# A change to a kernel

A Trainium2 kernel in raw Bass. Each change is traced through the code before it is run; then its result is given, and at the end why.

## The inputs

From the reference program:

~~~python
D_MODEL = 1024
BATCH = 1
SEQ = 256
DEPTH = 1
POOL_WIDTH = D_MODEL // 2
POOL_WINDOWS = (2, 4, 8, 16)
POOL_GROUPS = len(POOL_WINDOWS)
POOL_GC = POOL_WIDTH // POOL_GROUPS
HEAD_DIM = 64
ATTN_HEADS = (D_MODEL // 2) // HEAD_DIM
ATTN_WIDTH = ATTN_HEADS * HEAD_DIM
MOBA_BLOCK = 256
MOBA_TOPK = 3
QUERY_CHUNK = 64
ROPE_THETA = 500000.0
ROT_DIM = HEAD_DIM // 4
N_BRANCH = 2
IN_WIDTH = 2 * POOL_WIDTH + 4 * ATTN_WIDTH + N_BRANCH * D_MODEL
EPS = 1e-6
DEPTH_2 = 2
CHUNK = 64
Q_BLOCK = 128
N_HEADS_SB = 8
N_HEADS_DIFF = 4
N_HEADS_CHUNK = D_MODEL // HEAD_DIM
D_SB = N_HEADS_SB * HEAD_DIM
D_DIFF = N_HEADS_DIFF * 2 * HEAD_DIM
D_MIX = D_SB + D_DIFF
D_IN_EVEN = 3 * D_SB + 3 * D_DIFF
ROT_DIM_2 = HEAD_DIM // 4
LEFT_CHUNKS = 8
BAND = (LEFT_CHUNKS + 1) * CHUNK
REL_CLIP = 128
N_REL = 2 * REL_CLIP + 1
D_FF_DENSE = 2816
N_EXPERTS = 8
TOP_K = 2
D_FF_EXPERT = 3584
RMS_EPS = 1e-6
N_EVEN = (DEPTH_2 + 1) // 2
N_ODD = DEPTH_2 // 2
F32 = jnp.float32
DEPTH_3 = 2
def setup_inputs(seed=0):
    out = dict(first_inputs(seed))
    for name, value in second_inputs(seed + 1).items():
        if name != "x":
            out[name + "_2"] = value
    for name, value in third_inputs(seed + 2).items():
        if name != "x":
            out[name + "_3"] = value
    return out
def setup_inputs(seed=0):
    import zlib
    import numpy as np
    out = dict(_drawn_inputs(seed))
    spreads = {}
    factors = {'b_ada': 2.69,
     'ev_q_norm_2': 3.016,
     'od_attn_norm_2': 2.671,
     'od_q_norm_2': 3.609,
     'od_k_norm_2': 3.009,
     'nsa_pe_k_3': 64.0,
     'nsa_pe_v_3': 4.875,
     'norm_g_3': 3.029,
     'nsa_w_ck1_3': 4.294,
     'nsa_w_ck2_3': 4.076}
    for name, (base, spread) in spreads.items():
        noise = np.random.default_rng([zlib.crc32(name.encode()), seed]).standard_normal(out[name].shape)
        drawn = base * np.exp(spread * noise) if base else spread * noise
        out[name] = jnp.asarray(drawn.astype(out[name].dtype))
    for name, factor in factors.items():
        out[name] = (out[name] * factor).astype(out[name].dtype)
    return out
~~~

## The kernel

This version passes the check below. Parts that the changes do not touch are left out, as marked.

~~~python
from contextlib import ExitStack
import numpy as np
import concourse.bass as bass
from concourse import mybir
F32 = mybir.dt.float32
F32R = mybir.dt.float32r
BF16 = mybir.dt.bfloat16
I32 = mybir.dt.int32
ALU = mybir.AluOpType
ACT = mybir.ActivationFunctionType
AX = mybir.AxisListType
S = 256
TT = S // 128
D = 1024
KD = D // 128
# ... lines 16 to 29 left out
CPAD = 32
# ... lines 31 to 44 left out
SM = {}
# ... lines 46 to 63 left out
    end = (np.arange(128) % CPAD) * 16 + 31
# ... lines 65 to 83 left out
def build(nc, t):
    ctx = ExitStack()
    with ctx:
# ... lines 87 to 91 left out
        XTH = sb("XTH", [128, KD, S], F32R)
        XTL = sb("XTL", [128, KD, S], F32R)
        HTH = sb("HTH", [128, 4, S], F32R)
        HTL = sb("HTL", [128, 4, S], F32R)
        P = sb("P", [128, TT, 5120])
        QT = sb("QT", [128, 8, S])
        KT = sb("KT", [128, 8, S])
        O = sb("O", [128, TT, D])
# ... lines 100 to 105 left out
        half = sb("half", [128, 2])
# ... lines 107 to 122 left out
        bank = [ctx.enter_context(nc.psum_tensor(f"bank{b}", [128, 512], F32)) for b in range(8)]
        E = [scr[:, 384 * i:384 * i + 384] for i in range(3)]
        E_KEYS, E_COLS = KT[:, 4:6, :].rearrange("p a s -> p (a s)")[:, 0:384], P[:, 0, 512:896]
        PT = [scr[:, 1152:1536], scr[:, 1536:1920]]
# ... lines 127 to 141 left out
        def kcols(w, c0, n, k0=0, nk=KD):
# ... lines 143 to 186 left out
        c_out2 = rows_of(w["ev_w_out_2"], 0, KD)
        ff = [(512 * i, min(512, F_DENSE - 512 * i)) for i in range(-(-F_DENSE // 512))]
        NF = len(ff)
        c_gate, c_up, c_down = [None] * NF, [None] * NF, [None] * NF
        for f, (c0, n) in enumerate(ff):
# ... lines 192 to 239 left out
        consumed = sem("consumed")
# ... lines 241 to 244 left out
        def beyond(n, count):
            end = n + 1
# ... lines 247 to 261 left out
        dve_chain = sem("dve_chain")
        act_chain = sem("act_chain")
        turn_ready, turn_act, turn_dve = sem("turn_ready"), sem("turn_act"), sem("turn_dve")
        proj_act = sem("proj_act")
# ... lines 266 to 272 stand in the diff
                self.items, self.n, self.split = items, -(-len(items) // 2), split
                self.b, self.ba, self.bd = base["turn"], base["turn_act"], base["turn_dve"]
                self.na = self.n if split else (self.n + 1) // 2
                self.nd = self.n if split else self.n // 2
                base["turn"] += self.n
                base["turn_act"] += self.na
                base["turn_dve"] += self.nd
            def pe(self, pe, ready=lambda i: None, first=0, end=None):
                for i in range(first, self.n if end is None else end):
                    ready(i)
                    if i >= 4 and self.split:
                        pe.wait_ge(turn_dve, self.bd + i - 3)
                    elif i >= 4:
                        pe.wait_ge(turn_dve if i % 2 else turn_act, (self.bd if i % 2 else self.ba) + (i - 4) // 2 + 1)
                    for j, (src, _, _) in enumerate(self.items[2 * i:2 * i + 2]):
                        for tt in range(TT):
                            last = nc.tensor.transpose(self.at(i)[:, j * S + tt * 128:j * S + tt * 128 + 128],
                                                       src(tt), ident[:, :])
                    last.then_inc(turn_ready, 1)
            def act(self, act, first=0, end=None):
                for i in range(first, self.n if end is None else end, 1 if self.split else 2):
# ... lines 294 to 297 left out
                    last.then_inc(turn_act, 1)
            def dve(self, dve, first=0, end=None):
                for i in range(first if self.split else 1, self.n if end is None else end, 1 if self.split else 2):
                    if self.split:
                        dve.wait_ge(turn_act, self.ba + i + 1)
                    else:
                        dve.wait_ge(turn_ready, self.b + i + 1)
                    for j, (_, dest, scale) in enumerate(self.items[2 * i:2 * i + 2]):
                        src = self.at(i)[:, j * S:j * S + S]
                        if self.split:
                            last = nc.vector.scalar_tensor_tensor(out=dest[1], in0=src, scalar=1.0 if scale is None else scale,
                                                                  in1=dest[0].bitcast(F32), op0=ALU.mult, op1=ALU.subtract)
                        elif scale is None:
                            last = nc.vector.tensor_copy(dest, src)
                        else:
                            last = nc.vector.tensor_scalar(dest, src, scale, None, ALU.mult)
                    last.then_inc(turn_dve, 1)
            def at(self, i):
                return bank[self.banks[i % len(self.banks)]]
            def wait(self, eng):
                eng.wait_ge(turn_act, self.ba + self.na)
                if self.nd:
# ... lines 320 to 325 stand in the diff
                self.n = len(self.groups)
                self.b, self.ba, self.bd = base["turn"], base["turn_act"], base["turn_dve"]
                self.na, self.nd = (self.n + 1) // 2, self.n // 2
                base["turn"] += self.n
                base["turn_act"] += self.na
                base["turn_dve"] += self.nd
            def pe(self, pe, first=0, end=None):
                for i in range(first, self.n if end is None else end):
                    key, srcs, _, _ = self.groups[i]
                    if i >= 4:
                        pe.wait_ge(turn_dve if i % 2 else turn_act, (self.bd if i % 2 else self.ba) + (i - 4) // 2 + 1)
                    for j, src in enumerate(srcs):
                        for tt in range(TT):
                            at_ = j * S + (1 - tt if key else tt) * 128
                            last = nc.tensor.transpose(bank[4 + i % 4][:, at_:at_ + 128], src(tt), ident[:, :])
                    last.then_inc(turn_ready, 1)
            def act(self, act, first=0, end=None):
                for i in range(first, self.n if end is None else end, 2):
# ... lines 344 to 346 left out
                    nc.scalar.activation(dest, src, ACT.Copy, scale=how).then_inc(turn_act, 1)
            def dve(self, dve, first=0, end=None):
                for i in range(first + 1, self.n if end is None else end, 2):
                    key, _, dest, how = self.groups[i]
                    src = bank[4 + i % 4][:, :]
                    dve.wait_ge(turn_ready, self.b + i + 1)
                    nc.vector.tensor_scalar(dest, src, how, None, ALU.mult).then_inc(turn_dve, 1)
            def wait(self, eng):
                eng.wait_ge(turn_act, self.ba + self.na)
                eng.wait_ge(turn_dve, self.bd + self.nd)
            def wait_queries(self, eng):
                eng.wait_ge(turn_act, self.ba + 2)
                eng.wait_ge(turn_dve, self.bd + 2)
        def three(out, x, wt, k, start, stop, check=False):
# ... lines 361 to 363 left out
        class Project:
# ... lines 365 to 371 left out
            def pe(self, pe, operand, beside={}, late=None):
                by_parts = self.by_parts
                steps = [(c, part) for part in range(2) for c in range(by_parts)]
                steps += [(c, part) for c in range(by_parts, len(self.jobs)) for part in range(len(self.jobs[c][0]))]
                for c, part in steps:
                    chunks, width, _, _ = self.jobs[c]
                    if part == 0 and c in beside:
                        beside[c]()
                    if part == 0 and c >= max(2, by_parts):
                        pe.wait_ge(proj_act, self.ba + c - 1)
                    n, k0, nk = chunks[part]
                    if (c, part) in beside:
                        beside[c, part]()
                    wt = take(pe, n)
                    if c == self.narrow:
                        self.columns(pe, wt)
                        continue
                    order = [(tt, k) for tt in range(TT) for k in range(nk)]
                    if c == 0:
                        order = [(tt, k) for k in range(nk) for tt in range(TT)]
                    for tt, k in order:
                        if (c, part, tt) in beside and k == 0:
                            beside[c, part, tt]()
                        if late and c == 0 and tt == 0 and k0 + k == 2:
                            late()
                        if c == 0 and tt == 0:
                            operand.wait_tiles(pe, k0 + k + 1)
                        last = three(self.out(c, tt)[:, 0:width], self.lhs(k0 + k, tt), wt, k,
                                     k0 + k == 0, k0 + k == KD - 1, check=True)
                    last.then_inc(consumed, 1)
            def columns(self, pe, wt):
# ... lines 403 to 407 left out
                last.then_inc(consumed, 1)
# ... lines 409 to 418 left out
            def narrow_act(self, act, n):
# ... lines 420 to 424 left out
                last.then_inc(proj_act, 1)
            def act(self, act, beside={}, during={}):
                for c, (chunks, width, dest, func) in enumerate(self.jobs):
# ... lines 428 to 431 left out
                    if c == self.narrow:
                        nc.scalar.activation(self.tall, bank[2 * c % 4][0:width, 0:S], ACT.Copy).then_inc(tall_set, 1)
                    else:
# ... lines 435 to 438 left out
                        last.then_inc(proj_act, 1)
                    if c in beside:
                        beside[c]()
            def dve(self, dve, beside={}, during={}):
                for c, (chunks, _, _, _) in enumerate(self.jobs):
                    split_until(dve, beyond(chunks[-1][0], SPLIT - 1))
                    if c in during:
                        during[c]()
                    if c in beside:
                        dve.wait_ge(proj_act, self.ba + c + 1)
                        beside[c]()
            def wait(self, eng):
                eng.wait_ge(proj_act, self.ba + len(self.jobs))
        class OutProduct:
            def __init__(self, chunks, lhs, outs=None, part_ps=None):
# ... lines 454 to 460 stand in the diff
                        late()
                    if operand:
                        operand.wait_tiles(pe, k0 + nk - (0 if operand.n > 2 else self.chunks[0][1]))
                    wt = take(pe, n)
                    closing = closes and n == self.chunks[-1][0]
                    order = [(k, half, tt) for k in range(nk) for tt in range(TT) for half in range(2)]
                    if closing:
# ... lines 468 to 473 stand in the diff
                        if late and late_k and n == self.chunks[1][0] and (k, half, tt) == (late_k, 0, 0):
                            late()
                        if closing and k == 0 and PARTS.index((half, tt)) in between:
                            between[PARTS.index((half, tt))]()
                        cut = [x[:, :, half * 512:half * 512 + 512] for x in wt]
                        last = three(self.outs(half, tt)[:, :], self.lhs(k0 + k, tt), cut, k,
                                     first and k0 + k == 0, last_ and k0 + k == total - 1, check=True)
                        if closing and k == nk - 1 and (half, tt) != PARTS[-1]:
                            last.then_inc(self.part_ps, 1)
                    last.then_inc(consumed, 1)
            def early_splits(self, eng):
                split_until(eng, beyond(self.chunks[-1][0], SPLIT - 2))
            def splits(self, eng):
                split_until(eng, beyond(self.chunks[-1][0], SPLIT - 1))
            def wait(self, eng):
                used(eng, self.chunks[-1][0])
        class Attention:
            def __init__(self, units, dv, bias, finish, pe_mask=None, bias_ready=None, fourth=E_COLS, spare_ready=None):
                self.spare_ready = spare_ready
                self.units, self.dv, self.bias, self.finish = units, dv, bias, finish
# ... lines 494 to 501 stand in the diff
            def scores(self, pe, p):
                pair_ = (2 * p, 2 * p + 1)
# ... lines 504 to 507 left out
                if self.pe_mask:
                    for i in pair_:
                        nc.tensor.matmul(self.score_bank(i)[:, 0:384], identb[:, :], self.pe_mask[:, :], start=True, stop=False,
                                         skip_group_check=True)
                for t0, (a, n) in enumerate(((0, 128), (128, 256))):
                    for i in pair_:
                        q, k, _ = self.units[i]
                        last = nc.tensor.matmul(self.score_bank(i)[:, a:a + n], q[:, a:a + 128], k[:, 128 - 128 * t0:256],
                                                start=not self.pe_mask, stop=True, skip_group_check=True)
# ... lines 517 to 532 stand in the diff
                nc.tensor.matmul(bank[g % 2 * 2][:, o], p[:, 0:128], v(0), start=True, stop=True,
                                 skip_group_check=True)
                nc.tensor.matmul(bank[g % 2 * 2 + 1][:, o], p[:, 128:256], v(1), start=True, stop=False,
# ... lines 536 to 542 stand in the diff
                        self.scores(pe, p)
                    for a in range(2):
                        if 1 <= p <= N:
# ... lines 546 to 555 stand in the diff
                    act.wait_ge(maxed, self.u + i + 1)
                    if uu == 0 and g >= 2:
                        act.wait_ge(grouped, self.g + g - 1)
                    for t0, (a, n) in enumerate(((0, 128), (128, 256))):
                        e = self.E[i % 4][:, a:a + n]
# ... lines 561 to 566 stand in the diff
                dve.wait_ge(scored, self.u + i + 1)
                if i >= 4:
                    dve.wait_ge(turned, self.u + i - 3)
# ... lines 570 to 575 left out
            def copy(self, dve, j):
                dve.wait_ge(turned, self.u + j + 1)
                if j >= 2:
                    dve.wait_ge(valued, self.u + j - 1)
                nc.vector.tensor_copy(PT[j % 2], bank[6 + j % 2][:, 0:384]).then_inc(copied, 1)
            def dve(self, dve, early=None, gate=None):
                N, G = len(self.units) // 2, self.G
# ... lines 583 to 588 stand in the diff
                for p in range(N + 3):
                    for a in range(2):
                        if p < N:
                            self.highest(dve, 2 * p + a)
# ... lines 593 to 599 stand in the diff
                    if p in due:
                        g, tiles_ = due[p]
                        if 0 in tiles_:
                            dve.wait_ge(valued, self.u + (g + 1) * G)
                            link(dve, nc.vector.reciprocal(rr[:, :, 0:G], rs[:, g % 2, :, 0:G]))
                        self.finish(dve, g, tiles_)
            def wait(self, eng):
                eng.wait_ge(grouped, self.g + len(self.units) // self.G)
# ... lines 608 to 619 left out
        def head(h, first=0, key=None):
# ... lines 621 to 628 left out
        xt = lambda kt, tt: (XTH[:, kt, tt * 128:tt * 128 + 128], XTL[:, kt, tt * 128:tt * 128 + 128])
# ... lines 630 to 632 left out
        x_ready, squared, x_half, y_half, x_done, o_copied, out_ps = (
            sem("norm_" + x) for x in ("x", "squared", "half", "y_half", "done", "copied", "out_ps"))
# ... lines 635 to 646 left out
        C = vec[:, VEC_ROWS["c"][0]:VEC_ROWS["c"][0] + 8]
# ... lines 648 to 662 left out
        TA1 = Transposes([(lambda tt, k=k: O[:, tt, k * 128:k * 128 + 128], xt_dest(4 + k), None) for k in range(4)],
                         split=True)
        gated1 = sem("gated1")
        AUP1 = OutProduct(c_aup, lambda kt, tt: xt(4 + kt, tt), lambda half, tt: bank[4 + 2 * half + tt], up_ps)
        merged = sem("merged")
        TM1 = Transposes([(lambda tt, k=k: P[:, tt, 3072 + k * 128:3200 + k * 128], xt_dest(k), None) for k in range(8)],
                         split=True)
        OUT1 = OutProduct(c_out1, xt)
        gfin_in, gfin2_in = sem("gfin_in"), sem("gfin2_in")
        GAIN = KT[:, 4:8, :].rearrange("p k s -> p (k s)")
# ... lines 673 to 683 stand in the diff
                    last = nc.vector.tensor_tensor(O[:, tt, g * 512:g * 512 + 512].rearrange("p (u d) -> p u d", d=DH),
                                                   get().bank_of(g, tt), per_head(tt, 8, DH), ALU.mult)
                if 1 in tiles_:
                    last.then_inc(grouped, 1)
# ... lines 688 to 692 left out
        def masked(i, t0):
# ... lines 694 to 712 left out
        def diff_finish(dve, g, tiles_):
# ... lines 714 to 721 left out
            last.then_inc(grouped, 1)
            dve.wait_ge(grouped, A2.g + g + 1)
# ... lines 724 to 730 left out
                    last = nc.vector.tensor_copy(O[:, tt, 0:512], bank[tt][:, :])
                last.then_inc(st_done, 1)
        A2 = Attention([(*head(u, first=4), values(2560 + 128 * (u // 2), 128)) for u in range(8)], 128,
# ... lines 734 to 740 stand in the diff
        ht = lambda kt, tt: (HTH[:, kt, tt * 128:tt * 128 + 128], HTL[:, kt, tt * 128:tt * 128 + 128])
        DOWN = [OutProduct(c_down[f], ht) for f in range(NF)]
        HID = P[:, 0, 0:2048].rearrange("p (f t n) -> p f t n", f=2, t=TT)
# ... lines 744 to 747 left out
        T4 = Transposes(normed(("od_attn", 0), X), split=True)
        P4 = Project([(c_in3[i], 512, pcol(512 * i, 512), ACT.Copy) for i in range(6)], xt, scale=0)
# ... lines 750 to 755 left out
        A4 = Attention([(*head(h), values(2048 + 64 * h, 64)) for h in range(16)], 64, rel_bias,
                       plain_finish(lambda: A4), bias_ready=rel_ready)
        TO4, OUT4 = halves_out(c_out3)
# ... lines 759 to 767 left out
        at_ = [0]
# ... lines 769 to 825 left out
        def c_bias(i, t0):
            at_ = (4096 if i < 8 else 1024) + 256 * (i % 4)
            return P[:, (i % 8) // 4, at_ + 128 * (1 - t0):at_ + 256]
        def gate_half(dve, signal, half_):
            o = O[:, :, half_ * 512:half_ * 512 + 512]
            nc.vector.tensor_tensor(o, o, P[:, :, 3072 + half_ * 512:3584 + half_ * 512], ALU.mult).then_inc(signal, 1)
        def c_ready(dve, i):
            if i % 8 == 0:
# ... lines 834 to 840 stand in the diff
        TO6, OUT6 = halves_out(c_out4)
        T7 = Transposes(normed(("norm3", 8), X), split=True)
        P7 = Project([(c_in5[i], 512, pcol(in5_order[i], 512), ACT.Copy) for i in range(5)]
                     + [(c_g5, 48, pcol(2560, 48), ACT.Sigmoid)]
                     + [(c_z5[i], 512, pcol(3072 + 512 * i, 512), ACT.Silu) for i in range(2)], xt, scale=0,
# ... lines 846 to 861 left out
        KCT = scr[:, 1152:1408].rearrange("p (g a c) -> p g a c", g=4, a=2)
        VCB = scr[:, 1408:1664]
# ... lines 864 to 870 stand in the diff
                    dve.wait_ge(w_added, 2 * (g - 1))
                link(dve, nc.vector.tensor_tensor(rr[:, :, :], rr[:, :, :], gates, ALU.mult))
            for tt in tiles_:
                nc.vector.tensor_tensor(weighted(g, tt).rearrange("p (u d) -> p u d", d=DH), A7.bank_of(g, tt),
                                        per_head(tt, 8, DH), ALU.mult).then_inc(w_made, 1)
            if 1 in tiles_:
                dve.wait_ge(w_made, 2 * g + 2)
                dve.sem_inc(grouped, 1)
        def weighted(g, tt):
            return P[:, tt, 4096 + 512 * (g % 2):4608 + 512 * (g % 2)]
        w_made, w_added = sem("w_made"), sem("w_added")
# ... lines 882 to 892 stand in the diff
        out_set, out_sent = sem("out_set"), sem("out_sent")
        counts = {"dve": 0, "act": 0, "pool": 0}
# ... lines 895 to 907 left out
        def reach(eng, signal, count, n, per_tile=MOE_CHUNKS):
            eng.wait_ge(signal, moe_tiles[eng.engine] * per_tile + count if after_moe(n) else count)
# ... lines 910 to 913 left out
        def accumulate(dve, n):
            kind, h, k0, nk = ada[n]
            acc = ADA_GATE if kind == "gate" else ADA_SUM[kind, h]
            last_ = kind != "gate" and k0 + nk == (4 if (kind, h) == ("shift", 1) else KD)
            for k in range(nk):
                wk, ck = slot_ap(n, *stream[n][1:])[:, k, :], C[:, k0 + k:k0 + k + 1]
# ... lines 920 to 930 left out
        def split_hi(act, n, nk, width):
            wh = parts(n, nk, width)[0]
            nc.scalar.activation(wh, slot_ap(n, nk, width), ACT.Copy).then_inc(hi_made, 1)
# ... lines 934 to 936 left out
        def split_until(eng, end):
            start = next_split.get(eng.engine, 0)
            limit = len(stream) if eng.engine in moe_tiles else N0
            for n in range(start, min(end, limit)):
# ... lines 941 to 947 left out
                elif n in beside_sum:
                    eng.sem_inc(lo_made, 1)
                elif n in ada:
                    eng.wait_ge(landed[n % RING], 16 * (n // RING + 1))
# ... lines 952 to 973 left out
        def scaled(eng, kind="root"):
            eng.wait_ge(ms_ready, counts[kind])
# ... lines 976 to 982 left out
        def square(act, tt, src, col0=0, to=1):
# ... lines 984 to 1001 left out
        def add_to_x(dve, seam, last_part, T, before=lambda: None, beside=lambda: None, outs=lambda half, tt: bank[2 * tt + half]):
# ... lines 1003 to 1188 left out
        def _(pool):
# ... lines 1190 to 1306 left out
            for h0 in (0, 8):
                if h0:
                    TQ6.wait(pool)
                for j in range(2):
# ... lines 1311 to 1317 stand in the diff
            pool.wait_ge(q_o, 2)
            for g in range(4):
                for tt in range(TT):
# ... lines 1321 to 1328 stand in the diff
            act.dma_start(O[0:NVEC_IN, 1, 0:128], t["vec"]).then_inc(vec_in, 16)
            act.dma_start(LATE[0:24, :], t["b_ada"].rearrange("a (r p) -> (a r) p", p=128)).then_inc(late_in, 16)
            act.dma_start(LATE[24:32, :], t["g_norm"].rearrange("a (r p) -> (a r) p", p=128)).then_inc(late_in, 16)
# ... lines 1332 to 1334 left out
            for tt in range(TT):
                nc.scalar.activation(XN[:, tt, :], X[:, tt, :], ACT.Copy, scale=stat[:, tt:tt + 1]).then_inc(xn_set, 1)
# ... lines 1337 to 1339 left out
            def x_columns(i):
# ... lines 1341 to 1346 left out
                last.then_inc(turn_act, 1)
# ... lines 1348 to 1373 left out
            for half_ in range(2):
                nc.scalar.activation(GATE[:, 512 * half_:512 * half_ + 512], bank[half_][:, :], ACT.Copy).then_inc(gate_set, 1)
# ... lines 1376 to 1586 left out
        def _(dve):
# ... lines 1588 to 2024 left out
            for tt in range(TT):
                dve.wait_ge(q_v, tt + 1)
                ov = O[:, tt, :].rearrange("p (g r d) -> p r g d", g=4, r=4)
                for b in range(2):
                    for r in range(2):
# ... lines 2030 to 2036 stand in the diff
            split_until(dve, c_out5[2][0] + 1)
            TO7[1].dve(dve)
            OUT7[0].splits(dve)
            OUT7[1].early_splits(dve)
# ... lines 2041 to 2048 left out
            for i, (half, tt) in enumerate(PARTS):
                if i < 3:
                    dve.wait_ge(out_ps, 3 * 6 + i + 1)
                else:
                    OUT7[1].wait(dve)
                at_h = slice(half * 512, half * 512 + 512)
                nc.vector.tensor_tensor(X[:, tt, at_h], OUT7[1].outs(half, tt)[:, :], X[:, tt, at_h], ALU.add).then_inc(x_half, 1)
# ... lines 2056 to 2058 left out
                nc.vector.tensor_tensor(O[:, tt, at_h], X[:, tt, at_h], GAIN[:, at_h], ALU.mult).then_inc(y_half, 1)
# ... lines 2060 to 2067 left out
        def _(pe):
# ... lines 2069 to 2072 left out
            def idle_products(b, n):
                for _ in range(n):
                    nc.tensor.matmul(bank[b][:, 0:384], identb[:, :], mask_past[:, :], start=True, stop=True,
                                     skip_group_check=True)
# ... lines 2077 to 2101 left out
            def heads1():
                pe.wait_ge(roped, 1)
                pe.wait_ge(proj_act, P1.ba + 3)
                TQ1.pe(pe)
            def differences():
                pe.wait_ge(band_in, 32)
                pe.wait_ge(proj_act, P1.ba + 4)
                TQ1.wait(pe)
                for g in range(4):
                    out = bank[4 + g // 2][:, 256 * (g % 2):256 * (g % 2) + 256]
                    nc.tensor.matmul(out, P[:, 0, g * 128:g * 128 + 128], BAND[:, g, 0:256], start=True, stop=False,
                                     skip_group_check=True)
# ... lines 2114 to 2150 left out
            def stick_scores(heads):
                for i0 in heads[::2]:
                    for i in (i0, i0 + 1):
                        nc.tensor.matmul(ST_BANK[i][:, 0:384], identb[:, :], mask_past[:, :], start=True, stop=False,
                                         skip_group_check=True)
                    for a in (0, 1):
                        for i in (i0, i0 + 1):
# ... lines 2158 to 2160 left out
                            else:
                                nc.tensor.matmul(z[:, 256:384], k[:, 0:128], q[:, 128:256], start=False, stop=True,
                                                 skip_group_check=True).then_inc(st_z, 1)
            def first_sticks():
                TS2.wait(pe)
                stick_scores(range(4))
                pe.wait_ge(proj_act, P2.ba + 5)
                stick_scores(range(4, 6))
            P2.pe(pe, T2, {(4, 1): heads2, 5: first_sticks}, late_tiles(pe, 0, T2))
            def stick_weights(heads):
                for i in heads:
# ... lines 2172 to 2174 left out
                    nc.tensor.matmul(r[:, 128:256], neg_ones[:, :], e[:, 256:384], start=False, stop=True,
                                     skip_group_check=True)
                    nc.tensor.matmul(r[:, 256:384], neg_tri[:, :], e[:, 256:384], start=False, stop=True,
                                     skip_group_check=True).then_inc(st_r, 1)
            def stick_values(heads):
                for j in heads:
# ... lines 2181 to 2185 left out
                    nc.tensor.matmul(bank[1][:, o], p[:, 256:384], v(1), start=False, stop=True,
                                     skip_group_check=True).then_inc(st_v, 1)
# ... lines 2188 to 2199 left out
            TO2[0].wait(pe)
# ... lines 2201 to 2204 left out
            TO2[1].wait(pe)
            OUT2[1].pe(pe, first=False, closes=True, between=early_tiles(pe, 1, T3))
            late3 = late_tiles(pe, 1, T3)
            def hidden(chunks, outs, n, operand=None, between=None):
                for c, k0, nk in chunks:
                    if between and k0:
                        between()
                    wt = take(pe, c)
                    order = [(tt, k) for tt in range(TT) for k in range(nk)]
                    if operand:
                        order = [(tt, k) for k in range(nk) for tt in range(TT)]
                    for tt, k in order:
                        if operand and tt == 0:
                            if k0 + k == 2:
                                late3()
                            operand.wait_tiles(pe, k0 + k + 1)
                        last = three(outs[tt][:, 0:n], xt(k0 + k, tt), wt, k, k0 + k == 0, k0 + k == KD - 1, check=True)
                    last.then_inc(consumed, 1)
# ... lines 2223 to 2229 left out
            for f, (c0, n) in enumerate(ff):
# ... lines 2231 to 2237 left out
                if f >= 1:
                    DOWN[f - 1].pe(pe, first=f == 1, last_=False,
                                   late=(lambda: turn_hidden_tiles(NF - 1)) if f == NF - 1 else None)
# ... lines 2241 to 2243 left out
            DOWN[-1].pe(pe, first=False, closes=True, between=early_tiles(pe, 2, T4))
            P4.pe(pe, T4, late=late_tiles(pe, 2, T4))
            P4.wait(pe)
# ... lines 2247 to 2255 stand in the diff
            pe.wait_ge(const_set, 11)
            for kt in range(KD):
                if kt == 4:
# ... lines 2259 to 2274 left out
            nc.tensor.matmul(bank[2][:, 8:16], past01[:, :], MASK[:, 1, :], start=False, stop=True,
                             skip_group_check=True).then_inc(pos_ps, 1)
# ... lines 2277 to 2282 left out
            with pe.Fori(0, tiles) as w:
                def product(key, k0, outs):
# ... lines 2285 to 2287 left out
                    wt = parts(n, nk, width)
# ... lines 2289 to 2297 left out
                    last.then_inc(consumed, 1)
# ... lines 2299 to 2346 left out
            def forget_sums():
# ... lines 2348 to 2353 left out
                nc.tensor.matmul(bank[4][0:16, 128:256], FL(1), ident[:, :], start=False, stop=True,
                                 skip_group_check=True).then_inc(f_c, 1)
            def queries6():
                pe.wait_ge(f_cc, 1)
                pe.wait_ge(proj_act, P6.ba + 3)
                TQ6.pe(pe, 0, 4)
            def keys6():
                pe.wait_ge(proj_act, P6.ba + 5)
                TQ6.pe(pe, 4)
            P6.pe(pe, T6, {(2, 1): lambda: P6.turn_columns(pe, 1), 4: forget_sums, 5: queries6, 6: keys6}, late6)
# ... lines 2364 to 2372 stand in the diff
                pe.wait_ge(roped, 4)
                T7.wait(pe)
# ... lines 2375 to 2380 left out
            def first_layer_part(i, j):
                pe.wait_ge(c_lo, 2 * i + j + 1)
                if i:
                    pe.wait_ge(turn_dve, TQ7.bd + 1)
                wt = take(pe, c_ck1[2 * i + j])
# ... lines 2386 to 2388 left out
                last.then_inc(consumed, 1)
            def turn_hidden(i):
                pe.wait_ge(c_s, i + 1)
                pe.wait_ge(turn_dve if i else turn_act, TQ7.bd + 2 if i else TQ7.ba + 2)
# ... lines 2393 to 2395 left out
            def second_layer(i):
                pe.wait_ge(c_hTh, i + 1)
                wt = take(pe, c_ck2[i])
# ... lines 2399 to 2403 left out
                last.then_inc(consumed, 1)
# ... lines 2405 to 2438 left out
            for tt in range(TT):
                pe.wait_ge(proj_act, P7.ba + 7 + tt)
                for r in range(4):
                    last = nc.tensor.matmul(bank[2 * tt + r // 2][:, 256 * (r % 2):256 * (r % 2) + 256],
                                            CPT[tt][:, r * 128:r * 128 + 128], VCB, start=True, stop=True, skip_group_check=True)
# ... lines 2444 to 2452 stand in the diff
    from concourse.bass_utils import run_bass_kernel_spmd
    arrays = {n: np.ascontiguousarray(inputs[n]) for n in (
# ... lines 2455 to 2474 left out
~~~

## The check

Each version is built for the chip and then run in the instruction-level simulator with its race detector on. The run must end, and the outputs must be finite and agree with the reference within bounds. A version can fail by a data race, a semaphore race, a deadlock, NaN or inf, wrong values, a read of memory that it has not written, or a refusal by the build. The simulator fills memory that was never written with NaN and refuses most reads of bytes that still belong to an earlier tile.

## Change 1, to the kernel above

~~~diff
--- before.py
+++ after.py
@@ -266,7 +266,7 @@
         tall_set, tall_turned = sem("tall_set"), sem("tall_turned")
         scored, maxed, exped, turned, copied, valued, grouped = (
             sem(x) for x in ("scored", "maxed", "exped", "turned", "copied", "valued", "grouped"))
-        base = {"turn": 0, "turn_act": 0, "turn_dve": 0, "proj_act": 0, "unit": 0, "group": 0}
+        base = {"turn": 0, "turn_act": 0, "turn_dve": 0, "proj_act": 0, "unit": 0, "group": 0, "exped": 0, "copied": 0}
         class Transposes:
             def __init__(self, items, split=False, banks=(4, 5, 6, 7)):
                 self.banks = banks
@@ -320,6 +320,8 @@
                     eng.wait_ge(turn_dve, self.bd + self.nd)
             def wait_tiles(self, eng, n):
                 eng.wait_ge(turn_dve, self.bd + -(-n // 2))
+            def wait_uppers(self, eng, n):
+                eng.wait_ge(turn_act, self.ba + -(-n // 2))
         class HeadTransposes:
             def __init__(self, queries, keys):
                 self.groups = [(False, *q) for q in queries] + [(True, *k) for k in keys]
@@ -454,7 +456,7 @@
                 self.chunks, self.lhs = chunks, lhs
                 self.outs, self.part_ps = outs or (lambda half, tt: bank[2 * tt + half]), part_ps or out_ps
             def pe(self, pe, first=True, last_=True, operand=None, closes=False, between={}, late=None, other_tokens=None,
-                   late_k=0):
+                   late_k=0, uppers=None):
                 total = self.chunks[-1][1] + self.chunks[-1][2]
                 for n, k0, nk in self.chunks:
                     if late and n == self.chunks[1][0] and not late_k:
@@ -468,6 +470,20 @@
                         order = [(k, half, tt) for half, tt in PARTS for k in range(nk)]
                     if other_tokens and n == self.chunks[0][0]:
                         order = [(k, half, tt) for tt in range(TT) for k in range(nk) for half in range(2)]
+                    if uppers:
+                        uppers.wait_tiles(pe, k0 + nk) if n != self.chunks[0][0] else uppers.wait_uppers(pe, nk)
+                    if uppers and n == self.chunks[0][0]:
+                        for x, lower in ((0, False), (1, True)):
+                            if lower:
+                                uppers.wait_tiles(pe, nk)
+                            for k, half, tt in order:
+                                at_h, out = slice(half * 512, half * 512 + 512), self.outs(half, tt)[:, :]
+                                for wk in (wt[:1] if lower else wt):
+                                    last = nc.tensor.matmul(out, self.lhs(k0 + k, tt)[x], wk[:, k, at_h], stop=False,
+                                                            start=first and not lower and k0 + k == 0 and wk is wt[0],
+                                                            skip_group_check=True)
+                        last.then_inc(consumed, 1)
+                        continue
                     for k, half, tt in order:
                         if other_tokens and n == self.chunks[0][0] and (k, half, tt) == (0, 0, 1):
                             other_tokens()
@@ -494,8 +510,11 @@
                 self.pe_mask, self.bias_ready = pe_mask, bias_ready
                 self.E = E + [fourth]
                 self.G = 512 // dv
-                self.u, self.g = base["unit"], base["group"]
+                self.u, self.g, self.x, self.c = base["unit"], base["group"], base["exped"], base["copied"]
+                self.late = len(units) - 2
                 base["unit"] += len(units)
+                base["exped"] += len(units) + 2
+                base["copied"] += self.late
                 base["group"] += len(units) // self.G
             def score_bank(self, i):
                 return bank[(2 if i // 2 == 1 else 4) + i % 2]
@@ -517,16 +536,19 @@
                         if t0:
                             last.then_inc(scored, 1)
             def turn(self, pe, j):
-                pe.wait_ge(exped, self.u + j + 1)
+                pe.wait_ge(exped, self.x + j + 1)
                 if j >= 2:
-                    pe.wait_ge(copied, self.u + j - 1)
+                    pe.wait_ge(copied, self.c + j - 1)
                 for c in range(3):
                     last = nc.tensor.transpose(bank[6 + j % 2][:, c * 128:c * 128 + 128],
                                                self.E[j % 4][:, c * 128:c * 128 + 128], ident[:, :])
                 last.then_inc(turned, 1)
             def weigh(self, pe, j):
                 g, uu = j // self.G, j % self.G
-                pe.wait_ge(copied, self.u + j + 1)
+                if j < self.late:
+                    pe.wait_ge(copied, self.c + j + 1)
+                else:
+                    pe.wait_ge(exped, self.x + j + 3)
                 if uu == 0 and g >= 2:
                     pe.wait_ge(grouped, self.g + g - 1)
                 v, p, o = self.units[j][2], PT[j % 2], slice(uu * self.dv, (uu + 1) * self.dv)
@@ -536,7 +558,7 @@
                                  skip_group_check=True)
                 nc.tensor.matmul(bank[g % 2 * 2 + 1][:, o], p[:, 256:384], v(0), start=False, stop=True,
                                  skip_group_check=True).then_inc(valued, 1)
-            def pe(self, pe, early=None, first=0):
+            def pe(self, pe, early=None, first=0, slots=(1, 2)):
                 N = len(self.units) // 2
                 for p in range(N + 2):
                     if first <= p < N:
@@ -546,10 +568,11 @@
                             self.turn(pe, 2 * (p - 1) + a)
                         if p >= 2:
                             self.weigh(pe, 2 * (p - 2) + a)
-                        if early and (p, a) in ((N, 1), (N + 1, 0)):
-                            if p == N:
+                        if early and 2 * (p - N) + a in slots:
+                            at_ = slots.index(2 * (p - N) + a)
+                            if at_ == 0:
                                 pe.wait_ge(maxed, self.u + 2 * N)
-                            early(1 - a)
+                            early(at_)
             def act(self, act):
                 for i in range(len(self.units)):
                     g, uu = i // self.G, i % self.G
@@ -561,6 +584,10 @@
                         last = nc.scalar.activation(e, e, ACT.Exp, bias=nmax[:, i % 4, t0:t0 + 1], scale=-1.0,
                                                     accum_out=rs[:, g % 2, t0, uu:uu + 1])
                     last.then_inc(exped, 1)
+                for j in (self.late, self.late + 1):
+                    act.wait_ge(turned, self.u + j + 1)
+                    act.wait_ge(valued, self.u + j - 1)
+                    nc.scalar.activation(PT[j % 2], bank[6 + j % 2][:, 0:384], ACT.Copy).then_inc(exped, 1)
             def highest(self, dve, i):
                 if self.bias_ready:
                     self.bias_ready(dve, i)
@@ -583,6 +610,8 @@
                 due = {}
                 for g in range(len(self.units) // G):
                     p = (g + 1) * G // 2 + 2
+                    if p == N - 2:
+                        p += 1
                     due[p] = (g, (0,) if p < N - 2 else (0, 1))
                     if p < N - 2:
                         due[p + 1] = (g, (1,))
@@ -593,7 +622,7 @@
                     if gate and p == N:
                         gate()
                     for a in range(2):
-                        if 1 <= p <= N:
+                        if 1 <= p < N:
                             self.copy(dve, 2 * (p - 1) + a)
                     if early and p == N:
                         early()
@@ -673,11 +702,11 @@
         GATE = QT[:, 4:8, :].rearrange("p k s -> p (k s)")
         XN = P[:, :, 3072:4096]
         LAMS = QT[:, 4, :]
-        def halves_out(chunks, scale=None):
+        def halves_out(chunks, scale=None, banks=((4, 5), (2, 3)), outs=((0, 1), (6, 7))):
             def items(i):
                 return [(src, dest, scale if i else None) for src, dest, _ in normed(None)[4 * i:4 * i + 4]]
-            return ([Transposes(items(i), split=True, banks=((4, 5), (0, 1))[i]) for i in range(2)],
-                    [OutProduct(chunks[2 * i:2 * i + 2], xt, lambda half, tt: bank[4 + 2 * half + tt]) for i in range(2)])
+            return ([Transposes(items(i), split=True, banks=banks[i]) for i in range(2)],
+                    [OutProduct(chunks[2 * i:2 * i + 2], xt, lambda half, tt: bank[outs[half][tt]]) for i in range(2)])
         def plain_finish(get):
             def finish(dve, g, tiles_):
                 for tt in tiles_:
@@ -734,7 +763,7 @@
                        masked, diff_finish, bias_ready=values_out)
         o2 = sem("o2")
         SUBLN = lam[:, 1:2]
-        TO2, OUT2 = halves_out(c_out2, SUBLN)
+        TO2, OUT2 = halves_out(c_out2, SUBLN, ((4, 5), (0, 1)), ((4, 5), (6, 7)))
         o_squared = sem("o_squared")
         T3 = Transposes(normed(("ev_ffn", 0), X), split=True)
         ffn_silu, ffn_mul, ffn_T, ffn_Th, ffn_Tl = (sem("ffn_" + x) for x in ("silu", "mul", "T", "Th", "Tl"))
@@ -834,7 +863,9 @@
                 dve.wait_ge(c_in[i // 8], 16 * 4)
         def gate6(dve):
             dve.wait_ge(grouped, A6.g + 1)
-            gate_half(dve, g6, 0)
+            for c0 in (0, 256):
+                o = O[:, :, c0:c0 + 256]
+                nc.vector.tensor_tensor(o, o, P[:, :, 3072 + c0:3328 + c0], ALU.mult).then_inc(g6, 1)
         A6 = Attention([(*head(h), values(2048 + 64 * h, 64)) for h in range(16)], 64, c_bias,
                        plain_finish(lambda: A6), pe_mask=mask_past, bias_ready=c_ready)
         g6 = sem("g6")
@@ -864,7 +895,7 @@
         CS = [O[:, 0, 512:1024], O[:, 1, 0:512]]
         CPT = [scr[:, 512 * i:512 * i + 512] for i in range(2)]
         def nsa_finish(dve, g, tiles_):
-            branch, h0 = 1 + g // 2, (g % 2) * 8
+            branch, h0 = 1 + g % 2, (g // 2) * 8
             gates = P[:, :, 2560:2608].rearrange("p t (h b) -> p t h b", b=3)[:, :, h0:h0 + 8, branch]
             if 0 in tiles_:
                 if g >= 2:
@@ -882,11 +913,8 @@
         def last_ready(dve, i):
             if i == 0:
                 dve.wait_ge(mask_set, 3)
-        def gate7(dve):
-            dve.wait_ge(w_added, 6)
-            gate_half(dve, g7, 0)
         A7 = Attention([(*head(h, key=b * 4 + h // 4), values((1792, 2304)[b] + 64 * (h // 4), 64))
-                              for b in range(2) for h in range(16)], 64, masked, nsa_finish, bias_ready=last_ready,
+                              for h0 in (0, 8) for b in range(2) for h in range(h0, h0 + 8)], 64, masked, nsa_finish, bias_ready=last_ready,
                        spare_ready=lambda pe: pe.wait_ge(q_o, 2))
         g7 = sem("g7")
         TO7, OUT7 = halves_out(c_out5)
@@ -1311,7 +1339,7 @@
                     for b in range(2):
                         rows_ = c_rows[h0 + 4 * j:h0 + 4 * j + 4, 128 * (1 - b):128 * (1 - b) + 128]
                         pool.dma_start(c_home(h0, j)[:, :, b, :], rows_.partition_broadcast(128)).then_inc(c_in[h0 // 8], 16)
-            pool.wait_ge(g6, 2)
+            pool.wait_ge(g6, 3)
             nc.gpsimd.memset(FLAT(KT), 0.0).then_inc(ones_set, 1)
             nc.gpsimd.memset(P[:, :, 3072:4096], 0.0).then_inc(ones_set, 1)
             nc.gpsimd.memset(scr[:, 1152:1664], 0.0).then_inc(ones_set, 1)
@@ -1321,8 +1349,13 @@
                     pool.wait_ge(w_made, 2 * g + tt + 1)
                     if 2 * g + tt:
                         pool.wait_ge(w_added, 2 * g + tt)
-                    o = O[:, tt, (g % 2) * 512:(g % 2) * 512 + 512]
+                    o = O[:, tt, (g // 2) * 512:(g // 2) * 512 + 512]
                     nc.gpsimd.tensor_tensor(o, o, weighted(g, tt), ALU.add).then_inc(w_added, 1)
+                if g == 1:
+                    pool.wait_ge(w_added, 4)
+                    for tt in range(TT):
+                        o = O[:, tt, 0:512]
+                        nc.gpsimd.tensor_tensor(o, o, P[:, tt, 3072:3584], ALU.mult).then_inc(g7, 1)
         N_CONST = 8
         @block.scalar
         def _(act):
@@ -2030,7 +2063,7 @@
                         src = bank[2 * tt + b][:, 256 * r:256 * r + 256].rearrange("p (g d) -> p g d", g=4)
                         last = nc.vector.tensor_copy(ov[:, 2 * r + b], src)
                 last.then_inc(q_o, 1)
-            A7.dve(dve, lambda: TO7[0].dve(dve), lambda: gate7(dve))
+            A7.dve(dve, lambda: TO7[0].dve(dve))
             A7.wait(dve)
             dve.wait_ge(w_added, 8)
             gate_half(dve, g7, 1)
@@ -2247,9 +2280,8 @@
             pe.wait_ge(roped, 3)
             TQ4.pe(pe)
             TQ4.wait(pe)
-            A4.pe(pe, lambda a: (pe.wait_ge(grouped, A4.g + 1), TO4[0].pe(pe, first=a, end=a + 1)))
-            TO4[0].wait(pe)
-            OUT4[0].pe(pe, last_=False, late=lambda: (A4.wait(pe), TO4[1].pe(pe)))
+            A4.pe(pe, lambda a: (pe.wait_ge(grouped, A4.g + 1), TO4[0].pe(pe, first=a, end=a + 1)), slots=(2, 3))
+            OUT4[0].pe(pe, last_=False, uppers=TO4[0], late=lambda: (A4.wait(pe), TO4[1].pe(pe)))
             OUT4[1].pe(pe, first=False, operand=TO4[1], closes=True, between=early_tiles(pe, 3, T5))
             late5 = late_tiles(pe, 3, T5)
             pe.wait_ge(r_lo, 1)
@@ -2364,9 +2396,8 @@
             P6.wait(pe)
             TQ6.wait(pe)
             pe.wait_ge(const_set, 11)
-            A6.pe(pe, lambda a: (pe.wait_ge(g6, 1), TO6[0].pe(pe, first=a, end=a + 1)))
-            TO6[0].wait(pe)
-            OUT6[0].pe(pe, last_=False, late=lambda: (pe.wait_ge(g6, 2), TO6[1].pe(pe)))
+            A6.pe(pe, lambda a: (pe.wait_ge(g6, a + 1), TO6[0].pe(pe, first=a, end=a + 1)), slots=(2, 3))
+            OUT6[0].pe(pe, last_=False, uppers=TO6[0], late=lambda: (pe.wait_ge(g6, 3), TO6[1].pe(pe)))
             OUT6[1].pe(pe, first=False, operand=TO6[1], closes=True, between=early_tiles(pe, 5, T7))
             late7 = late_tiles(pe, 5, T7)
             def raw_blocks():
@@ -2444,9 +2475,8 @@
                 last.then_inc(q_v, 1)
             P7.wait(pe)
             TQ7.wait(pe)
-            A7.pe(pe, lambda a: (pe.wait_ge(g7, 1), TO7[0].pe(pe, first=a, end=a + 1)))
-            TO7[0].wait(pe)
-            OUT7[0].pe(pe, last_=False, late=lambda: (pe.wait_ge(g7, 2), TO7[1].pe(pe)))
+            A7.pe(pe, lambda a: (pe.wait_ge(g7, 2), TO7[0].pe(pe, first=a, end=a + 1)))
+            OUT7[0].pe(pe, last_=False, uppers=TO7[0], late=lambda: (pe.wait_ge(g7, 3), TO7[1].pe(pe)))
             OUT7[1].pe(pe, first=False, operand=TO7[1], closes=True)
 def kernel(**inputs):
     import concourse.bacc as bacc
~~~

### Trace

1. The hunks in order.
 - `base` gains `exped` and `copied` counters.
 - `wait_uppers` waits on `turn_act` only.
 - `OutProduct.pe` gains `uppers`: the first chunk runs an upper pass (x=0), then a lower pass (x=1).
 - `Attention` gains `late = len(units) - 2`. The last two PT copies move from DVE to ACT, signalled on `exped`.
 - `pe` gains `slots`; a group due at p = N-2 moves to N-1; DVE copies stop at p < N.
 - `halves_out`: default TO[1] banks become (2,3), outputs become half 0 → banks 0,1 and half 1 → banks 6,7. TO2/OUT2 pass explicit banks.
 - `gate6` gives two `g6` increments, so the later wait becomes 3.
 - `nsa_finish` and A7's units are reordered; `gate7` is replaced by two Pool multiplies incrementing `g7`.
 - The PE calls for A4, A6 and A7 drop `TO*[0].wait` and pass `uppers`.

2. Counters. For 16 units, late = 14. DVE copies units 0..13 (p = 1..7), so `copied` gains 14. `turn(15)` waits c+14, which is met. ACT makes 16 exps and 2 copies, 18 increments, equal to `len(units) + 2`. `weigh(14)` waits x+17 (first ACT copy) and `weigh(15)` waits x+18. For 32 units: late = 30, `weigh(31)` waits x+34. The bases agree for the following attention.

3. Does the ACT copy overwrite PT too early? For j=14 it waits `turned` u+15 and `valued` u+13, so unit 12, the last reader of PT[0], is finished. For j=15 it waits u+14, so unit 13 is finished. DVE's earlier write of the same PT preceded those weighs. Ordered.

4. Can the late copies deadlock? PE at p=N issues turn(14), weigh(12), turn(15), weigh(13), then weigh(14). The ACT waits for unit 14 are satisfied by turn(14) and weigh(12); those for unit 15 by turn(15) and weigh(13). With slots (2,3) the early transposes follow weighs 14 and 15. DVE blocks in `early()` at p=8 until they come, but none of those weighs needs DVE beyond the copies of p=7. No cycle.

5. `due`. For N=8: g=0 gives p=6=N-2, moved to 7, tiles (0,1); g=1 gives 10, the last trip of range(11). For N=16: g0 at 6 and 7, g1 at 10 and 11, g2 at 14 moved to 15 with both tiles, g3 at 18. Every group is finished once. Within trip p the printed order is `highest`, `gate`, copies, `early`, then the due `finish`.

6. A7's new order: group g has heads 8*(g//2).. and branch g%2. `branch, h0 = 1 + g % 2, (g // 2) * 8` matches, and Pool's `o` half g//2 matches. `masked`'s body is left out; A2 uses the same function with a different unit list. The verdict does not rest on it.

7. The Pool multiply: `pool.wait_ge(w_added, 4)` covers both adds of half 0 in both tiles. P columns 3072:3584 come from P7, and `P7.wait(pe)` precedes A7's scores, which lead through DVE to `w_made`. All operands are in SBUF, so GpSimd may take them. `g7` gets increments 1, 2 from Pool and 3 from DVE, after `w_added` 8. The Trainium skill's GPSIMD page says each core begins an instruction only after its share of the former one, so the later adds finish after the multiplies; the count 2 cannot be reached by DVE's increment instead. The `g7` values hold.

8. `g6`: DVE increments for columns 0:256, 256:512, then the second half. TO6[0] item pair a covers 256 columns, so `wait_ge(g6, a + 1)` matches; the waits for 3 match.

9. The upper pass. The start flag is `first and not lower and k0+k == 0 and wk is wt[0]`, one start per output bank at k=0, then hi×lo, then lo×hi. The arithmetic is complete, and the lower pass waits on `turn_dve`.

10. Are output banks 0 and 1 free when the upper pass begins? In A4 and A6, group 0 uses banks 0,1 (`bank[g % 2 * 2]` and the next). A4's early callback waits `grouped, A4.g + 1`; A6's `g6` follows `dve.wait_ge(grouped, A6.g + 1)`. The group-0 reads are complete there. Group 1 sits in banks 2,3, and TO[1] writes those only in `late`, after `A4.wait` or `g6` 3. Banks 6,7 are read last by the ACT copies, which the final weighs await. These two close.

11. The same question for A7. It has four groups: g=0 and g=2 in banks 0,1, g=1 and g=3 in banks 2,3. The last reader of banks 0,1 is group 2's `nsa_finish`, on DVE at the end of p=15, through `A7.bank_of(g, tt)`. OUT7[0]'s upper pass writes banks 0,1 with a start. Which PE wait covers that read?
 - `pe.wait_ge(g7, 2)`: Pool issues those multiplies inside g == 1, needing `w_made` 4 and `w_added` 4, so DVE only through p=11.
 - `maxed` u+32: made by `highest` for units 30, 31 at the start of p=15, before the finish.
 - `copied` c+30: copies of units 28, 29 at p=15, also before the finish.
 - `weigh(24)`'s `grouped, self.g + g - 1` is g+2 for g=3: groups 0 and 1 only. ACT's exp wait is the same.
 - `exped` for weighs 30, 31: ACT copies depending on `turned` and `valued`, both PE.
 - `wait_uppers`: `turn_act`, ACT evacuations of TO7[0]'s transposes.
 None covers group 2.

12. What was removed? The old `gate7` held `dve.wait_ge(w_added, 6)`, which needs group 2's `w_made`, and its `g7` increment was awaited by PE. The old outputs also used banks 4 to 7. The new lower pass does wait on `turn_dve`, whose DVE work at p=16 follows group 2's finish, but the upper pass has already written.

13. Could `take(pe, n)` supply the order through a DVE weight split? Its body is left out. After A7, the printed DVE code calls `split_until(dve, c_out5[2][0] + 1)`, and P7's `dve` splits `SPLIT - 1` chunks beyond its last, so the first output chunk's split most plausibly precedes A7. The remaining printed lines show no later DVE signal. The PSUM page says a TensorE write and a VectorE read on one bank and quadrant at once collide, and nothing holds the write here.

14. The remaining default change: T5 and T7 use banks 4 to 7, from the closing parts on. Banks 4,5 are free after TO[0]'s lowers; 6,7 need the second half added first, by the waits of `late_tiles`; its body and that of `early_tiles` are left out.

15. Weighing: the counters, copies and reordering hold. The fault is the unordered pair in step 11, group 2's reads of banks 0,1 against OUT7[0]'s upper matmuls, independent of whether timing happens to separate them. The forecast is a data race on PSUM banks; the residual doubt is the unseen `take`.

Verdict before the run: it fails with a data race (chance of passing: 14 in 100).

### Result

The version failed with a data race.

~~~text
PsumBankConflict: PSUM bank conflict (core 0): PE WRITE(bank0) and the earlier DVE READ(bank0) both use PSUM bank 0, partitions 0-31, and nothing orders them: the earlier instruction is DVE instruction #1678 and engine PE is only synchronized with DVE instructions through #1675.
Prior Instruction I-5036 : DVE TensorTensor wait:S[dve_chain]>=165 out=[dt.float32@P_set+4096:[[10240, 128], [1, 512]]] in=[dt.float32@bank0_set:[[512, 128], [1, 512]], dt.float32@rr_set:[[16, 128], [1, 8], [0, 64]]] op=AluOpType.mult  update:S[w_made]++1
Current Instruction I-11206 :  PE Matmult wait:S[turn_act]>=67 out=[dt.float32@bank0_set:[[512, 128], [1, 512]]] in=[dt.float32r@WH_set:[[6144, 128], [1, 512]], dt.float32r@XTH_set:[[2048, 128], [1, 128]]] start_tensor_calc=True stop_tensor_calc=False tile_size=(128, 128) tile_position=(0, 0) 
~~~

## Trying a fix

Step 11: I-5036, DVE instruction #1678, is group 2's tile-0 multiply from bank0, signalling `w_made`; PE's I-11206 starts OUT7[0] there, waiting on `turn_act` and synchronized only through #1675. PE needs `grouped` at A7.g + 3, which also covers tile 1 in bank 1.

~~~diff
--- before.py
+++ after.py
@@ -2477,4 +2477,5 @@
             TQ7.wait(pe)
             A7.pe(pe, lambda a: (pe.wait_ge(g7, 2), TO7[0].pe(pe, first=a, end=a + 1)))
+            pe.wait_ge(grouped, A7.g + 3)
             OUT7[0].pe(pe, last_=False, uppers=TO7[0], late=lambda: (pe.wait_ge(g7, 3), TO7[1].pe(pe)))
             OUT7[1].pe(pe, first=False, operand=TO7[1], closes=True)
~~~

Group 2 increments `grouped` only after `w_made` reaches 6, so both bank reads precede the upper matmuls. Its finish at p=15 needs values and additions that do not depend on OUT7[0], so the wait closes no cycle. Group 3's increment follows on the same DVE queue, which keeps the count safe. The remaining risk is a fault later in the output product or its left-out tail; the like paths of A4 and A6 make that small. Chance of passing: 90 in 100.

The patched version passed the check.

The run confirms that waiting for `grouped` at A7.g + 3 ends the conflict and that no later fault shows; the patched version was not run on a chip. The patch cures the fault. It gives up only the overlap of the first upper matmuls with group 2's finish, which was the hazard itself, and it keeps the new banks, the ACT copies, the Pool multiplies and the upper pass.

## Why change 1 failed

The deciding rule is from the PSUM page of the Trainium skill: a TensorE write and a VectorE read of one bank and quadrant must be ordered. By that page an overlap on a chip raises an error and spoils the read; whether the two do overlap there was not tested. Before the change the outputs sat in banks 4 to 7, and `gate7` waited for `w_added` 6, which needs group 2's `w_made`.

The trace in hindsight. Steps 11 and 12 decide the case, and both hold: the first by listing the PE waits, the second by naming the order lost with `gate7`. Step 13 rested on the left-out body of `take` and on where the first output chunk is split; the message settles that no such wait covers the read. Step 14 rested on the left-out `early_tiles` and `late_tiles`, step 6 left the body of `masked` unread, and step 10 cleared A4 and A6; the patched version keeps all of these and passed the check.

To carry over. When a change moves matmul outputs to PSUM banks that an earlier phase still drains, find the last group in those banks and check that the first write to each bank is ordered after that group's reads of it, by a wait of the writing engine or by a chain through other engines, above all where a removed helper carried that order.
